# A change to a kernel

A Trainium2 kernel in Tile. Each change is traced through the code before it is run; then its result is given, and at the end why.

## The inputs

From the reference program:

~~~python
D_MODEL = 1024
BATCH = 1
SEQ = 1024
DEPTH = 2
D_MIX = 2 * D_MODEL
W_POOL = D_MIX // 4
W_FFT = D_MIX // 4
W_SSD = D_MIX // 4
W_ATTN = D_MIX - W_POOL - W_FFT - W_SSD
POOL_WINDOWS = (2, 4, 8, 16)
POOL_GC = W_POOL // len(POOL_WINDOWS)
SSD_HEAD_DIM = 64
SSD_HEADS = W_SSD // SSD_HEAD_DIM
SSD_GROUPS = 2
SSD_STATE = 128
CONV_K = 4
CONV_LEFT = 2
CONV_CH = W_SSD + 2 * SSD_GROUPS * SSD_STATE
CHUNK = 128
HEAD_DIM = 64
N_Q_HEADS = W_ATTN // HEAD_DIM
N_KV_HEADS = 2
Q_PER_KV = N_Q_HEADS // N_KV_HEADS
KV_W = N_KV_HEADS * HEAD_DIM
ROPE_AXIS_DIM = HEAD_DIM // 2
ROPE_THETA = 10000.0
GRID_W = 64
BLOCK_Q = CHUNK
N_META = 16
META_PAD = (-N_META) % CHUNK
NORM_EPS = 1e-6
SPLIT_SIZES = (W_POOL, W_POOL, W_FFT, W_FFT, CONV_CH, W_SSD, 2 * SSD_HEADS, W_ATTN, KV_W, KV_W, W_ATTN)
IN_COLS = sum(SPLIT_SIZES)
kernel_name = "hybrid_pool_fourier_ssd_gqa_encoder"
_drawn_inputs = setup_inputs
def setup_inputs(seed: int = 0) -> dict:
    key = jax.random.key(seed)
    ks = jax.random.split(key, 16)
    f32 = jnp.float32
    nrm = lambda k, shape, s: jax.random.normal(k, shape, f32) * s
    x = nrm(ks[0], (BATCH, SEQ, D_MODEL), 1.0)
    meta_tokens = nrm(ks[1], (N_META, D_MODEL), 1.0)
    norm_w = 1.0 + nrm(ks[2], (DEPTH, D_MODEL), 0.02)
    w_in = nrm(ks[3], (DEPTH, D_MODEL, IN_COLS), D_MODEL ** -0.5)
    w_out = nrm(ks[4], (DEPTH, D_MIX, D_MODEL), D_MIX ** -0.5)
    pool_w = nrm(ks[5], (DEPTH, len(POOL_WINDOWS), POOL_GC, POOL_GC), POOL_GC ** -0.5)
    pool_scale = 1.0 + nrm(ks[6], (DEPTH, W_POOL), 0.02)
    fourier_w = nrm(ks[7], (DEPTH, W_FFT, W_FFT), W_FFT ** -0.5)
    conv_w = nrm(ks[8], (DEPTH, CONV_K, CONV_CH), CONV_K ** -0.5)
    conv_b = nrm(ks[9], (DEPTH, CONV_CH), 0.02)
    dt0 = jnp.exp(jax.random.uniform(ks[10], (DEPTH, 2, SSD_HEADS), f32, np.log(1e-3), np.log(1e-1)))
    dt_bias = dt0 + jnp.log(-jnp.expm1(-dt0))
    a_log = jnp.log(jax.random.uniform(ks[11], (DEPTH, 2, SSD_HEADS), f32, 1.0, 16.0))
    d_skip = 1.0 + nrm(ks[12], (DEPTH, SSD_HEADS), 0.1)
    ssd_norm_w = 1.0 + nrm(ks[13], (DEPTH, W_SSD), 0.02)
    q_norm_w = 1.0 + nrm(ks[14], (DEPTH, HEAD_DIM), 0.02)
    k_norm_w = 1.0 + nrm(ks[15], (DEPTH, HEAD_DIM), 0.02)
    return {"x": x, "meta_tokens": meta_tokens, "norm_w": norm_w, "w_in": w_in, "w_out": w_out,
            "pool_w": pool_w, "pool_scale": pool_scale, "fourier_w": fourier_w,
            "conv_w": conv_w, "conv_b": conv_b, "dt_bias": dt_bias, "a_log": a_log,
            "d_skip": d_skip, "ssd_norm_w": ssd_norm_w, "q_norm_w": q_norm_w, "k_norm_w": k_norm_w}
def setup_inputs(seed=0):
    import zlib
    import numpy as np
    out = dict(_drawn_inputs(seed))
    spreads = {}
    factors = {'pool_scale': 8.0, 'conv_b': 2.744, 'ssd_norm_w': 4.53, 'q_norm_w': 8.0, 'k_norm_w': 8.0}
    for name, (base, spread) in spreads.items():
        noise = np.random.default_rng([zlib.crc32(name.encode()), seed]).standard_normal(out[name].shape)
        drawn = base * np.exp(spread * noise) if base else spread * noise
        out[name] = __import__('jax').numpy.asarray(drawn.astype(out[name].dtype))
    for name, factor in factors.items():
        out[name] = (out[name] * factor).astype(out[name].dtype)
    return out
~~~

## The kernel

This version passes the check below. Parts that the changes do not touch are left out, as marked.

~~~python
from contextlib import ExitStack
import numpy as np
import concourse.bass as bass
import concourse.tile as tile
from concourse import mybir
from concourse._compat import with_exitstack
F32 = mybir.dt.float32
F32R = mybir.dt.float32r
AF = mybir.ActivationFunctionType
ALU = mybir.AluOpType
AX = mybir.AxisListType
PSUM = bass.MemoryType.PSUM
DRAM = bass.MemoryType.DRAM
D = 1024
SEQ = 1024
NM = 16
L = NM + SEQ
DEPTH = 2
EPS = 1e-6
CH = [(0, 348), (348, 346), (694, 346)]
SLOT = 1056
QC = 104
NQ = L // QC
KT = 9
HALF = L // 2
KCH = [(0, 262), (262, 260)]
WINDOWS = (2, 4, 8, 16)
T_UP, T_GP, T_FA, T_FB, T_GF, T_XBC, T_Z, T_Q, T_K, T_V, T_GA = 0, 4, 8, 10, 12, 16, 24, 28, 32, 33, 34
NT = 38
V_NW, V_PS, V_CW, V_CB, V_SN, V_DS, V_QN, V_KN, V_DTB, V_AL = 0, 8, 12, 44, 52, 56, 60, 61, 62, 63
NV = 64
C_ID, C_BLK, C_MF, C_MB, C_RC, C_CN = 0, 128, 256, 360, 464, 464 + 96
NC = C_CN + 257
MARKS = []
@with_exitstack
def hybrid_trunk(ctx: ExitStack, tc: tile.TileContext, io, out, depth=DEPTH, taps=None):
    nc = tc.nc
    taps = taps or {}
    def tap(name, ap, idx=None):
        if name in taps:
            nc.sync.dma_start(taps[name] if idx is None else taps[name][idx], ap)
    const = ctx.enter_context(tc.tile_pool(name="const", bufs=1))
    bigp = ctx.enter_context(tc.tile_pool(name="bigp", bufs=1))
    wp = ctx.enter_context(tc.tile_pool(name="wp", bufs=2))
    smp = ctx.enter_context(tc.tile_pool(name="smp", bufs=2))
    psp = ctx.enter_context(tc.tile_pool(name="psp", bufs=2, space=PSUM))
    drp = ctx.enter_context(tc.tile_pool(name="drp", bufs=1, space=DRAM))
    ct = const.tile([128, NC], F32, name="ct")
    nc.sync.dma_start(ct, io["consts"])
    vecs = const.tile([128, DEPTH * NV], F32, name="vecs")
    nc.sync.dma_start(vecs, io["vecs"])
    ident = ct[:, C_ID:C_ID + 128]
    blk = ct[:, C_BLK:C_BLK + 128]
    ones = const.tile([128, 128], F32, name="ones")
    nc.vector.memset(ones, 1.0)
    epst = const.tile([128, 1], F32, name="epst")
    nc.vector.memset(epst, EPS)
    NBIG = 35
    uid = [0]
    def nm(s):
        uid[0] += 1
        return f"{s}{uid[0]}"
    def big(dt=F32):
        return bigp.tile([128, SLOT], dt, name=nm("big"), tag="big", bufs=NBIG)
    def sm(dt=F32):
        return smp.tile([128, 348], dt, name=nm("sm"), tag="sm", bufs=8)
    def ps(tag, bufs=2):
        return psp.tile([128, 512], F32, name=nm("ps"), tag=tag, bufs=bufs)
    def f(ap):
        return ap.bitcast(F32)
    def split(hi, lo, src):
        nc.scalar.copy(hi, src)
        nc.vector.tensor_tensor(lo, src, f(hi), op=ALU.subtract)
    def mm3(out_ps, ah, al, bh, bl, start, stop):
        nc.tensor.matmul(out_ps, ah, bh, start=start, stop=False)
        nc.tensor.matmul(out_ps, ah, bl, start=False, stop=False)
        nc.tensor.matmul(out_ps, al, bh, start=False, stop=stop)
    def rstd(ssum, cw, n):
        lt = sm()
        nc.scalar.activation(lt[:, :cw], ssum, AF.Ln, bias=epst, scale=1.0 / n)
        y = sm()
        nc.scalar.activation(y[:, :cw], lt[:, :cw], AF.Exp, scale=-0.5)
        u = sm()
        nc.scalar.activation(u[:, :cw], y[:, :cw], AF.Square)
        nc.vector.scalar_tensor_tensor(u[:, :cw], ssum, n * EPS, u[:, :cw], op0=ALU.add, op1=ALU.mult)
        nc.vector.tensor_scalar(u[:, :cw], u[:, :cw], -0.5 / n, 1.5, op0=ALU.mult, op1=ALU.add)
        nc.vector.tensor_tensor(y[:, :cw], y[:, :cw], u[:, :cw], op=ALU.mult)
        return y
    class S:
        pass
    def vec(l, col, n=1):
        return vecs[:, l * NV + col:l * NV + col + n]
    def prenorm(l, h):
        hh = [big(F32R) for _ in range(8)]
        hl = [big(F32R) for _ in range(8)]
        for c0, cw in CH:
            ss = ps("xx")
            for d in range(8):
                sq = sm()
                nc.scalar.activation(sq[:, :cw], h[d][:, c0:c0 + cw], AF.Square)
                nc.tensor.matmul(ss[:, :cw], ones, sq[:, :cw], start=(d == 0), stop=(d == 7))
            rs = rstd(ss[:, :cw], cw, D)
            for d in range(8):
                t = sm()
                nc.vector.scalar_tensor_tensor(t[:, :cw], h[d][:, c0:c0 + cw], vec(l, V_NW + d), rs[:, :cw], op0=ALU.mult, op1=ALU.mult)
                split(hh[d][:, c0:c0 + cw], hl[d][:, c0:c0 + cw], t[:, :cw])
        return hh, hl
    def wsplit(raw, kk, cols=128):
        wh = wp.tile([128, 8, 128], F32R, name=nm("wh"), tag="wh", bufs=2)
        wl = wp.tile([128, 8, 128], F32R, name=nm("wl"), tag="wl", bufs=2)
        split(wh[:, :kk, :cols], wl[:, :kk, :cols], raw)
        return wh, wl
    def wraw(src, kk, cols=128):
        w = wp.tile([128, 8, 128], F32, name=nm("wr"), tag="wr", bufs=2)
        nc.sync.dma_start(w[:, :kk, :cols], src)
        return w[:, :kk, :cols]
    def proj(s, w, evac, cols=128):
        wh, wl = w
        for ci, (c0, cw) in enumerate(CH):
            p = ps("mm")
            for k in range(8):
                mm3(p[:cols, :cw], wh[:, k, :cols], wl[:, k, :cols], s.hh[k][:, c0:c0 + cw], s.hl[k][:, c0:c0 + cw], k == 0, k == 7)
            evac(ci, c0, cw, p[:cols, :cw])
    def win(l, t):
        return wsplit(wraw(io["w1"][l, t], 8), 8)
    def proj_copy(s, w, off=0):
        t = big()
        proj(s, w, lambda ci, c0, cw, p: nc.scalar.copy(t[:, off + c0:off + c0 + cw], p))
        return t
    def spill(l, s, t0, n, key):
        dst = drp.tile([n, 128, L], F32, name=nm("gd"))
        s.gd[key] = dst
        for i in range(n):
            def evac(ci, c0, cw, p):
                t = sm()
                nc.scalar.copy(t[:, :cw], p)
                nc.sync.dma_start(dst[i, :, c0:c0 + cw], t[:, :cw])
            proj(s, win(l, t0 + i), evac)
            yield
    def gate(s, key, i):
        g = big()
        nc.sync.dma_start(g[:, :L], s.gd[key][i])
        return silu_(g)
    def silu_(t):
        nc.scalar.activation(t[:, :L], t[:, :L], AF.Silu)
        return t
    def outproj(l, g, mixed, src, dst, keep=None):
        mh = [big(F32R) for _ in range(4)]
# ... lines 149 to 153 left out
        for d in range(8):
# ... lines 155 to 158 left out
            if src is not None:
                nc.sync.dma_start(ht[:, :L], src(d))
            wh, wl = wsplit(wraw(io["w2"][l, g, d], 4), 4)
            for c0, cw in CH:
                p = ps("mm")
                for k in range(4):
                    mm3(p[:, :cw], wh[:, k], wl[:, k], mh[k][:, c0:c0 + cw], ml[k][:, c0:c0 + cw], k == 0, k == 3)
                nc.vector.tensor_tensor(ht[:, c0:c0 + cw], ht[:, c0:c0 + cw], p[:, :cw], op=ALU.add)
            if dst is not None:
                nc.sync.dma_start(dst(d), ht[:, dst.c0:L] if hasattr(dst, "c0") else ht[:, :L])
            yield
    def pool_group(l, s, g):
        w = WINDOWS[g]
        u = big()
        nc.vector.memset(u[:, 0:8], 0.0)
        nc.vector.memset(u[:, 8 + L:16 + L], 0.0)
        proj(s, win(l, T_UP + g), lambda ci, c0, cw, p: nc.scalar.copy(u[:, 8 + c0:8 + c0 + cw], p))
        yield
        gt = gate(s, "p", g)
        yield
        pw = sm()[:, :128]
        nc.sync.dma_start(pw, io["pool_w"][l, g])
        pws = sm(F32R)
        pwh, pwl = pws[:, :128], pws[:, 128:256]
        split(pwh, pwl, pw)
        cur, m = u, 1
        while m < w:
            nxt = big()
            if m == 1:
                a, b = 1, 0
                lo, n = 1, L + 15
            else:
                a, b = m // 2, -(m // 2)
                lo, n = m, L + 16 - 2 * m
            nc.gpsimd.tensor_tensor(nxt[:, lo:lo + n], cur[:, lo - (1 if m == 1 else m // 2):lo - (1 if m == 1 else m // 2) + n], cur[:, lo + (0 if m == 1 else m // 2):lo + (0 if m == 1 else m // 2) + n], op=ALU.add)
            cur, m = nxt, 2 * m
        dh, dl = big(F32R), big(F32R)
        rc = ct[:, C_RC + 24 * g:C_RC + 24 * g + 24]
        e0, e1 = w // 2, w // 2 - 1
# ... lines 198 to 201 left out
        for c0, cw in CH:
            d = sm()
            nc.vector.scalar_tensor_tensor(d[:, :cw], cur[:, 8 + c0:8 + c0 + cw], 1.0 / w, u[:, 8 + c0:8 + c0 + cw], op0=ALU.mult, op1=ALU.subtract)
            split(dh[:, c0:c0 + cw], dl[:, c0:c0 + cw], d[:, :cw])
            p = ps("xx")
            mm3(p[:, :cw], pwh, pwl, dh[:, c0:c0 + cw], dl[:, c0:c0 + cw], True, True)
            nc.vector.scalar_tensor_tensor(o[:, c0:c0 + cw], p[:, :cw], vec(l, V_PS + g), gt[:, c0:c0 + cw], op0=ALU.mult, op1=ALU.mult)
        s.mix[g] = o
        yield
    def fft_tables(l, s):
        cc = big()
        nc.sync.dma_start(cc[:, :1026], io["cc"])
        cN = ct[0:1, C_CN:C_CN + 257]
        t = [big() for _ in range(4)]
        a = [t[i][:, 0:512] for i in range(4)]
        nc.vector.memset(t[2][0:1, 0:512], 0.0)
        wn = t[3][0:1, 512:1024]
        nc.sync.dma_start(a[0], io["fw"][l, 0])
        nc.sync.dma_start(a[1], io["fw"][l, 1])
        nc.sync.dma_start(t[2][1:128, 0:512], io["fw"][l, 2, 1:128])
        nc.sync.dma_start(a[3], io["fw"][l, 3])
        nc.sync.dma_start(wn, io["fw"][l, 2, 0:1])
        we = [t[0][:, 512:1024], t[1][:, 512:1024]]
        wo = [a[2], a[3]]
        for i in range(2):
            nc.vector.tensor_tensor(we[i], a[i], a[2 + i], op=ALU.add)
            nc.vector.tensor_tensor(wo[i], a[i], a[2 + i], op=ALU.subtract)
        s.m1, s.m2 = [], []
        for c in range(2):
            p = ps("xx")
            for m in range(2):
                nc.tensor.matmul(p, cc[:, m * 257 + c * 128:m * 257 + c * 128 + 128], we[m], start=(m == 0), stop=False)
            nc.tensor.matmul(p, cN[:, c * 128:c * 128 + 128], wn, start=False, stop=True)
            o = big(F32R)
            split(o[:, 0:512], o[:, 512:1024], p)
            s.m1.append(o)
        for c in range(2):
            p = ps("xx")
            for m in range(2):
                nc.tensor.matmul(p, cc[:, 514 + m * 256 + c * 128:514 + m * 256 + c * 128 + 128], wo[m], start=(m == 0), stop=(m == 1))
            o = big(F32R)
            split(o[:, 0:512], o[:, 512:1024], p)
            s.m2.append(o)
        p = ps("xx")
        for m in range(2):
            nc.tensor.matmul(p[0:1, :], cc[:, m * 257 + 256:m * 257 + 257], we[m], start=(m == 0), stop=False)
        nc.tensor.matmul(p[0:1, :], cN[:, 256:257], wn, start=False, stop=True)
        s.mn = big(F32R)[0:1, :1024]
        split(s.mn[:, 0:512], s.mn[:, 512:1024], p[0:1, :])
        yield
    def fft_proj(l, s):
        s.fe, s.fo = [], []
        for i in range(2):
            a = wraw(io["w1"][l, T_FA + i], 8)
            b = wraw(io["w1"][l, T_FB + i], 8)
            e_, o_ = big(), big()
            e = e_[:, :1024].rearrange("p (k c) -> p k c", c=128)
# ... lines 259 to 262 left out
                nc.vector.tensor_copy(e[:, :, 0:1], a[:, :, 0:1])
                nc.vector.tensor_copy(o[:, :, 0:1], b[:, :, 0:1])
            for kind, w in ((0, e), (1, o)):
                u = proj_copy(s, wsplit(w, 8))
                fo = big()
                if kind == 0:
                    nc.vector.tensor_copy(fo[:, 0:HALF + 1], u[:, 0:HALF + 1])
                    nc.vector.tensor_tensor(fo[:, 1:HALF], u[:, 1:HALF], u[:, HALF + 1:L][:, ::-1], op=ALU.add)
                else:
                    nc.vector.memset(fo[:, 0:1], 0.0)
                    nc.vector.tensor_tensor(fo[:, 1:HALF], u[:, 1:HALF], u[:, HALF + 1:L][:, ::-1], op=ALU.subtract)
# ... lines 274 to 301 left out
    def fft_outer(l, s):
        y = [big() for _ in range(4)]
        for ki, (k0, kw) in enumerate(KCH):
# ... lines 305 to 309 left out
            for d in range(4):
                pa, pb = ps("xx"), ps("xx")
                for kind, p in ((0, pa), (1, pb)):
                    u = (s.uc, s.us)[kind]
                    for n in range(5):
                        nn = min(128, HALF + 1 - kind - n * 128)
                        mm3(p[:, :kw], u[n][:nn, d * 128:d * 128 + 128], u[n][:nn, 512 + d * 128:512 + d * 128 + 128],
                            tab[n][:nn, 524 * kind:524 * kind + kw], tab[n][:nn, 524 * kind + 262:524 * kind + 262 + kw], n == 0, n == 4)
                a = sm()
                nc.scalar.copy(a[:, :kw], pa[:, :kw])
                w = min(kw, HALF + 1 - k0)
                nc.vector.tensor_tensor(y[d][:, k0:k0 + w], a[:, :w], pb[:, :w], op=ALU.subtract)
                r0 = 1 if k0 == 0 else 0
                r1 = min(kw, HALF - k0)
                nc.vector.tensor_tensor(y[d][:, L - k0 - r1 + 1:L - k0 - r0 + 1][:, ::-1], a[:, r0:r1], pb[:, r0:r1], op=ALU.add)
                yield
        s.fy = y
    def fft_mix(l, s):
        for d in range(4):
            nc.vector.tensor_tensor(s.fy[d][:, :L], s.fy[d][:, :L], gate(s, "f", d)[:, :L], op=ALU.mult)
        yield
    def qk_chunk(l, s, wcol, c0, cw, p):
        raw = sm()
        nc.scalar.copy(raw[:, :cw], p)
        sq = sm()
        nc.scalar.activation(sq[:, :cw], raw[:, :cw], AF.Square)
        ss = ps("xx")
        nc.tensor.matmul(ss[:, :cw], blk, sq[:, :cw], start=True, stop=True)
        rs = rstd(ss[:, :cw], cw, 64)
        nc.vector.scalar_tensor_tensor(raw[:, :cw], raw[:, :cw], vec(l, wcol), rs[:, :cw], op0=ALU.mult, op1=ALU.mult)
        sw = sm()
        nc.vector.stream_shuffle(sw[:, :cw], raw[:, :cw], [i ^ 1 for i in range(32)])
        nc.gpsimd.tensor_tensor(raw[:, :cw], raw[:, :cw], s.cos[:, c0:c0 + cw], op=ALU.mult)
        nc.vector.tensor_tensor(sw[:, :cw], sw[:, :cw], s.sin[:, c0:c0 + cw], op=ALU.mult)
        nc.vector.tensor_tensor(raw[:, :cw], raw[:, :cw], sw[:, :cw], op=ALU.add)
        return raw
    def att_kv(l, s):
        s.cos, s.sin = big(), big()
        nc.sync.dma_start(s.cos[:, :L], io["cosT"])
        nc.sync.dma_start(s.sin[:, :L], io["sinT"])
        s.k1 = [big(F32R) for _ in range(2)]
        s.k3 = [big(F32R) for _ in range(2)]
        for v in range(2):
            nc.vector.memset(f(s.k3[v])[64:65, :L], 1.0)
        def evac(ci, c0, cw, p):
            r = qk_chunk(l, s, V_KN, c0, cw, p)
            cs = slice(c0, c0 + cw)
            for v in range(2):
                src = r[64 * v:64 * v + 64, :cw]
                nc.scalar.copy(s.k1[v][0:64, cs], src)
                nc.scalar.copy(s.k1[v][64:128, cs], src)
                nc.vector.tensor_tensor(s.k3[v][0:64, cs], src, f(s.k1[v])[64 * v:64 * v + 64, cs], op=ALU.subtract)
        proj(s, win(l, T_K), evac)
        yield
        vt = proj_copy(s, win(l, T_V))
        s.vt = [big(F32R)[:, :1024].rearrange("p (k v c) -> p k v c", v=2, c=128) for _ in range(3)]
        for k0 in range(0, KT, 4):
            kn = min(4, KT - k0)
            rows = 128 if k0 < 8 else L - 1024
            p = ps("xx")
            for k in range(kn):
                nc.tensor.transpose(p[:rows, k * 128:k * 128 + 128], vt[:, (k0 + k) * 128:(k0 + k) * 128 + rows], ident)
            pv = p[:rows, :kn * 128].rearrange("p (k v c) -> p k v c", v=2, c=64)
            for v in range(2):
                hi = s.vt[k0 // 4][:rows, 0:kn, v, 0:64]
                lo = s.vt[k0 // 4][:rows, 0:kn, v, 64:128]
                split(hi, lo, pv[:, :, v])
        yield
    def att_q(l, s, t):
        s1 = [big(F32R) for _ in range(2)]
        def evac(ci, c0, cw, p):
            r = qk_chunk(l, s, V_QN, c0, cw, p)
            cs = slice(c0, c0 + cw)
            for e in range(2):
                src = r[64 * e:64 * e + 64, :cw]
                hi = s1[e][64 * e:64 * e + 64, cs]
                nc.scalar.copy(hi, src)
                nc.vector.tensor_tensor(s1[e][64 - 64 * e:128 - 64 * e, cs], src, f(hi), op=ALU.subtract)
        proj(s, win(l, T_Q + t), evac)
        s.s1[t] = s1
        yield
    def att_max(l, s, t):
        s1, k1 = s.s1[t], s.k1[t // 2]
        mx = wp.tile([128, KT, 2, 3], F32, name=nm("mx"), tag="mx", bufs=2)
        nc.vector.memset(mx[:, KT - 1], 0.0)
        for e in range(2):
            for q in range(KT):
                qn = min(128, L - q * 128)
                for ci, (c0, cw) in enumerate(CH):
                    p = ps("sc")
                    nc.tensor.matmul(p[:qn, :cw], s1[e][:, q * 128:q * 128 + qn], k1[:, c0:c0 + cw], start=True, stop=True)
                    nc.vector.tensor_reduce(mx[:qn, q, e, ci:ci + 1], p[:qn, :cw], axis=AX.X, op=ALU.max)
                yield
        mneg = wp.tile([128, KT, 2], F32, name=nm("mneg"), tag="mneg", bufs=2)
        nc.vector.tensor_reduce(mneg, mx, axis=AX.X, op=ALU.max, negate=True)
        row = big(F32R)
        for q0 in range(0, KT, 4):
            p = ps("xx")
            n = 0
            for q in range(q0, min(q0 + 4, KT)):
                qn = min(128, L - q * 128)
                nc.tensor.transpose(p[:2, n:n + qn], mneg[:qn, q, :], ident[:qn, :qn])
                n += qn
            nc.scalar.copy(row[:2, q0 * 128:q0 * 128 + n], p[:2, :n])
        s.q2[t] = []
        for e in range(2):
            q2 = big(F32R)
            nc.gpsimd.dma_start(q2[0:64, :L], s1[e][64 * e:64 * e + 64, :L])
            nc.gpsimd.dma_start(q2[64:65, :L], row[e:e + 1, :L])
            s.q2[t].append(q2)
        yield
    def att_main(l, s, t):
        v = t // 2
        s1, q2, k1, k3 = s.s1[t], s.q2[t], s.k1[v], s.k3[v]
        o = big()
        for c0, cw in CH:
            cs = slice(c0, c0 + cw)
            sums = None
            for e in range(2):
                r = slice(64 * e, 64 * e + 64)
                pv = ps("pv")
                acc = wp.tile([128, 348], F32, name=nm("acc"), tag="acc", bufs=2)
                first = None
                for k in range(KT):
                    kn = min(128, L - k * 128)
                    kr = slice(k * 128, k * 128 + kn)
                    p = ps("sc")
                    nc.tensor.matmul(p[:kn, :cw], k1[:, kr], s1[e][:, cs], start=True, stop=False)
                    nc.tensor.matmul(p[:kn, :cw], k3[0:65, kr], q2[e][0:65, cs], start=False, stop=True)
                    pf = wp.tile([128, 348], F32, name=nm("pf"), tag="pf", bufs=3)
                    ph = wp.tile([128, 348], F32R, name=nm("ph"), tag="ph", bufs=3)
                    pl = wp.tile([128, 348], F32R, name=nm("pl"), tag="pl", bufs=3)
                    nc.scalar.activation(pf[:kn, :cw], p[:kn, :cw], AF.Exp, scale=0.125)
                    nc.scalar.activation(ph[:kn, :cw], p[:kn, :cw], AF.Exp, scale=0.125)
                    nc.vector.tensor_tensor(pl[:kn, :cw], pf[:kn, :cw], f(ph)[:kn, :cw], op=ALU.subtract)
                    nc.tensor.matmul(pv[:, :cw], s.vt[k // 4][:kn, k % 4, v, :], ph[:kn, :cw], start=(k == 0), stop=False)
                    nc.tensor.matmul(pv[:, :cw], s.vt[k // 4][:kn, k % 4, v, :], pl[:kn, :cw], start=False, stop=(k == KT - 1))
                    if k == 0:
                        first = pf
                    elif k == 1:
                        nc.gpsimd.tensor_tensor(acc[:, :cw], first[:, :cw], pf[:, :cw], op=ALU.add)
                    else:
                        nc.gpsimd.tensor_tensor(acc[:kn, :cw], acc[:kn, :cw], pf[:kn, :cw], op=ALU.add)
                if sums is None:
                    sums = ps("xx")
                nc.tensor.matmul(sums[r, :cw], ones[:, :64], acc[:, :cw], start=True, stop=True)
                top = sm()
                nc.scalar.copy(top[r, :cw], pv[0:64, :cw])
                nc.vector.tensor_tensor(o[r, cs], top[r, :cw], pv[64:128, :cw], op=ALU.add)
                yield
            ri = sm()
            nc.vector.reciprocal(ri[:, :cw], sums[:, :cw])
            nc.vector.tensor_tensor(o[:, cs], o[:, cs], ri[:, :cw], op=ALU.mult)
        g = silu_(proj_copy(s, win(l, T_GA + t)))
        nc.vector.tensor_tensor(o[:, :L], o[:, :L], g[:, :L], op=ALU.mult)
        s.mix[12 + t] = o
        yield
    def ssd_dt(l, s):
        raw = wp.tile([128, 8, 128], F32, name=nm("wr"), tag="wr", bufs=2)
        nc.sync.dma_start(raw[:, :, :40], io["wdt"][l])
        x = big()
        proj(s, wsplit(raw[:, :, :40], 8, 40),
             lambda ci, c0, cw, p: nc.scalar.activation(x[:40, c0:c0 + cw], p, AF.Identity, bias=vec(l, V_DTB)[:40]), cols=40)
        e, u, dt = big(), big(), big()
        R = slice(0, 40)
        nc.scalar.activation(e[R, :L], x[R, :L], AF.Abs)
# ... lines 476 to 479 left out
        nc.vector.tensor_tensor(u[R, :L], u[R, :L], e[R, :L], op=ALU.subtract)
        nc.vector.scalar_tensor_tensor(dt[R, :L], x[R, :L], 0.0, u[R, :L], op0=ALU.max, op1=ALU.add)
        a = wp.tile([40, 1], F32, name=nm("a"), tag="a", bufs=1)
        nc.scalar.activation(a, vec(l, V_AL)[R], AF.Exp)
# ... lines 484 to 494 left out
        ce = wp.tile([40, NQ], F32, name=nm("ce"), tag="ce", bufs=1)
# ... lines 496 to 503 left out
        dec = wp.tile([40, NQ], F32, name=nm("dec"), tag="dec", bufs=1)
        nc.scalar.activation(dec, ce, AF.Exp)
        csd = drp.tile([NQ, 2, 8, QC], F32, name=nm("csd"))
        ecd = drp.tile([NQ, 2, 8, QC], F32, name=nm("ecd"))
        ded = drp.tile([2, 8, NQ], F32, name=nm("ded"))
# ... lines 509 to 513 left out
        s.decb = wp.tile([128, 2, 8, NQ], F32, name=nm("decb"), tag="decb", bufs=1)
        nc.sync.dma_start(s.decb, ded.rearrange("a r q -> (a r q)").partition_broadcast(128))
        s.tok = []
        for q in range(NQ):
# ... lines 518 to 521 left out
            nc.tensor.transpose(p[:QC, o:o + 104], t1[:104, q * QC:(q + 1) * QC], ident[:104, :104])
            nc.tensor.transpose(p[:QC, o + 104:o + 144], dt[:40, q * QC:(q + 1) * QC], ident[:40, :40])
            if q % 3 == 2 or q == NQ - 1:
                n = q - base + 1
                if base % 6 == 0:
                    t = big()
                o = 432 * (base // 3 % 2)
                nc.scalar.copy(t[:QC, o:o + n * 144], p[:QC, :n * 144])
                s.tok += [t[:QC, o + 144 * i:o + 144 * i + 144] for i in range(n)]
        yield
    def ssd_conv(l, s, t):
        x = big()
        nc.vector.memset(x[:, 0:2], 0.0)
        nc.vector.memset(x[:, 2 + L:4 + L], 0.0)
        proj(s, win(l, T_XBC + t), lambda ci, c0, cw, p: nc.scalar.copy(x[:, 2 + c0:2 + c0 + cw], p))
        y = big()
        nc.vector.tensor_scalar(y[:, :L], x[:, 0:L], vec(l, V_CW + t), vec(l, V_CB + t), op0=ALU.mult, op1=ALU.add)
        for j in range(1, 4):
            nc.vector.scalar_tensor_tensor(y[:, :L], x[:, j:j + L], vec(l, V_CW + 8 * j + t), y[:, :L], op0=ALU.mult, op1=ALU.add)
        s.xbc[t] = silu_(y)
        yield
    def ssd_tok(s, q):
        qs = slice(q * QC, (q + 1) * QC)
        px = ps("sc")
        for j in range(4):
            nc.tensor.transpose(px[:QC, j * 128:j * 128 + 128], s.xbc[j][:, qs], ident)
        pb = ps("xx")
        for g in range(2):
            nc.tensor.transpose(pb[:QC, g * 128:g * 128 + 128], s.xbc[4 + g][:, qs], ident)
        bt = sm()[:QC, :256]
        nc.scalar.copy(bt, pb[:QC, :256])
        return px, bt
    def hv(ap):
        return ap.rearrange("p (j a c) -> p j a c", a=2, c=64)
    def ssd_state(s, i, q, px, bt, st, xw):
        w = s.tok[q][:, 64 + 32 * i:72 + 32 * i].rearrange("p (a j) -> p j a", j=4)
        for a in range(2):
            nc.vector.tensor_tensor(hv(xw)[:, :, a], hv(px[:QC])[:, :, a], w[:, :, a].unsqueeze(2).broadcast_to([QC, 4, 64]), op=ALU.mult)
        p = ps("pv")
# ... lines 561 to 570 left out
        return new
    def ssd_off(s, i, q, st, tag, e):
        qs = slice(q * QC, (q + 1) * QC)
        p = ps(tag)
        for j in range(4):
            nc.tensor.matmul(p[:, j * QC:(j + 1) * QC], st[:, j * 128:j * 128 + 128], s.xbc[6 + j // 2][:, qs], start=True, stop=True)
        e = e[:, :4 * QC].rearrange("p (j t) -> p j t", t=QC)
        for a in range(2):
            nc.sync.dma_start(e[64 * a:64 * a + 64], s.ecd[q, i, 4 * a:4 * a + 4].partition_broadcast(64))
        return p[:, :4 * QC].rearrange("p (j t) -> p j t", t=QC), e
    def ssd_bwd(l, s):
        s.y = [big() for _ in range(4)]
        s.st = [big(), big()]
        st = None
# ... lines 585 to 598 left out
        st = None
# ... lines 600 to 651 left out
    def ssd_z(l, s):
        for j in range(4):
            s.z.append(gate(s, "z", j))
        yield
    def ssd_fin(l, s):
        for c0, cw in CH:
            cs = slice(c0, c0 + cw)
            ss = ps("xx")
            for j in range(4):
                nc.vector.scalar_tensor_tensor(s.y[j][:, cs], s.xbc[j][:, cs], vec(l, V_DS + j), s.y[j][:, cs], op0=ALU.mult, op1=ALU.add)
                nc.vector.tensor_tensor(s.y[j][:, cs], s.y[j][:, cs], s.z[j][:, cs], op=ALU.mult)
                sq = sm()
                nc.scalar.activation(sq[:, :cw], s.y[j][:, cs], AF.Square)
                nc.tensor.matmul(ss[:, :cw], ones, sq[:, :cw], start=(j == 0), stop=(j == 3))
            rs = rstd(ss[:, :cw], cw, 512)
            for j in range(4):
                nc.vector.scalar_tensor_tensor(s.y[j][:, cs], s.y[j][:, cs], vec(l, V_SN + j), rs[:, :cw], op0=ALU.mult, op1=ALU.mult)
        yield
    def run(*gens, mark=None):
        if MARKS is not None and mark:
            MARKS.append((mark, len(nc.cur_bb.bb.instructions)))
        for g in gens:
            for _ in g:
                pass
    def weave(a, b, na=1, nb=1):
        a, b = iter(a), iter(b)
        la = lb = True
        while la or lb:
            for _ in range(na):
                if la and next(a, StopIteration) is StopIteration:
                    la = False
            for _ in range(nb):
                if lb and next(b, StopIteration) is StopIteration:
                    lb = False
            yield
    def chain(*gens):
        for g in gens:
            yield from g
    def dsrc(t):
        return lambda d: t[d * 128:(d + 1) * 128, :]
    h = [big() for _ in range(8)]
    for d in range(8):
        nc.sync.dma_start(h[d][:, :L], io["xT"][d * 128:(d + 1) * 128, :])
    hsrc = dsrc(io["xT"])
    for l in range(depth):
        s = S()
        s.mix, s.s1, s.q2, s.xbc, s.z, s.gd = {}, {}, {}, {}, [], {}
        s.hh, s.hl = prenorm(l, h)
        for d in range(8):
            tap(f"hn{l}", f(s.hh[d])[:, :L], d)
        run(att_kv(l, s), att_q(l, s, 0), mark="kvq")
        att = chain(att_max(l, s, 0), att_q(l, s, 1), att_main(l, s, 0), att_max(l, s, 1), att_q(l, s, 2), att_main(l, s, 1),
                    att_max(l, s, 2), att_q(l, s, 3), att_main(l, s, 2), att_max(l, s, 3), att_main(l, s, 3))
        run(weave(att, chain(spill(l, s, T_GP, 4, "p"), spill(l, s, T_GF, 4, "f"), spill(l, s, T_Z, 4, "z")), 8, 1), mark="att")
        d0 = drp.tile([D, L], F32, name=nm("hd"))
        d1 = drp.tile([D, L], F32, name=nm("hd"))
        for t in range(4):
            tap(f"mix{l}", s.mix[12 + t][:, :L], 12 + t)
        run(outproj(l, 3, [s.mix[12 + t] for t in range(4)], hsrc, dsrc(d0)), mark="out att")
        run(*[pool_group(l, s, g) for g in range(4)], mark="pool")
        for t in range(4):
            tap(f"mix{l}", s.mix[t][:, :L], t)
        run(outproj(l, 0, [s.mix[t] for t in range(4)], dsrc(d0), dsrc(d1)), mark="out pool")
        run(fft_proj(l, s), mark="fft proj")
        run(ssd_dt(l, s), mark="dt")
        run(*[ssd_conv(l, s, t) for t in range(8)], mark="conv")
        run(fft_tables(l, s), fft_inner(l, s), mark="fft inner")
        run(fft_outer(l, s), mark="fft outer")
        run(fft_mix(l, s), mark="fft mix")
        for t in range(4):
            tap(f"mix{l}", s.fy[t][:, :L], 4 + t)
        run(ssd_bwd(l, s), mark="bwd")
        run(ssd_fwd(l, s), mark="fwd")
        h = [big() for _ in range(8)]
        run(outproj(l, 1, s.fy, dsrc(d1), None, h), mark="out fft")
        run(ssd_z(l, s), ssd_fin(l, s), mark="fin")
        for t in range(4):
            tap(f"mix{l}", s.y[t][:, :L], 8 + t)
        if l < depth - 1:
            d2 = drp.tile([D, L], F32, name=nm("hd"))
# ... lines 732 to 737 left out
def _rnd12(x):
    b = np.ascontiguousarray(x, np.float32).view(np.uint32).astype(np.uint64)
    b = (b + 0x7FF + ((b >> 12) & 1)) & 0xFFFFF000
    return b.astype(np.uint32).view(np.float32)
def _constants():
# ... lines 743 to 746 left out
    i = np.arange(QC)
    c[:QC, C_MF:C_MF + QC] = i[None, :] >= i[:, None]
    c[:QC, C_MB:C_MB + QC] = i[None, :] <= i[:, None]
    for g, w in enumerate(WINDOWS):
        for t in range(w // 2):
            c[:, C_RC + 24 * g + t] = f32(w) / f32(t + w // 2)
        e1 = w // 2 - 1
        for t in range(e1):
            c[:, C_RC + 24 * g + 12 + t] = f32(w) / f32(e1 - t + w // 2)
    sc = 1.0 / np.sqrt(float(L) * 512.0)
    m = np.arange(257)
    ang = 2 * np.pi / 512 * ((m[:, None] * m[None, :]) % 512)
    cm, sn = np.cos(ang) * sc, np.sin(ang) * sc
    c[0, C_CN:C_CN + 257] = cm[256]
    cc = np.concatenate([cm[:128], cm[128:256], sn[:128, :256], sn[128:256, :256]], 1).astype(f32)
    n = np.arange(640)
    k = np.arange(522)
    ang = 2 * np.pi / L * ((n[:, None] * k[None, :]) % L)
    dl = np.zeros((2, 5, 128, 1048), f32)
    for kind, tab in ((0, np.cos(ang)), (1, np.sin(ang))):
        tab = np.where(n[:, None] <= HALF, tab, 0.0)
        hi = _rnd12(tab)
        lo = _rnd12(tab - hi)
        for ki, (k0, kw) in enumerate(KCH):
            for p, part in ((0, hi), (1, lo)):
                o = 524 * kind + 262 * p
                dl[ki, :, :, o:o + kw] = part[:, k0:k0 + kw].reshape(5, 128, kw)
    rows = np.repeat(np.arange(16, dtype=f32), 64)
    cols = np.tile(np.arange(64, dtype=f32), 16)
# ... lines 776 to 778 left out
    ang = np.concatenate([rows[:, None] * freqs, cols[:, None] * freqs], 1).astype(f32).astype(np.float64)
    cos, sin = np.cos(ang), np.sin(ang)
    cosT = np.repeat(cos, 2, 1).T
    sinT = np.stack([-sin, sin], 2).reshape(L, 64).T
    cosT = np.ascontiguousarray(np.tile(cosT, (2, 1)), f32)
    sinT = np.ascontiguousarray(np.tile(sinT, (2, 1)), f32)
    return {"consts": c, "cc": cc, "dl": dl, "cosT": cosT, "sinT": sinT}
def _layout(i):
    a = {k: np.asarray(v) for k, v in i.items()}
    w_in = a["w_in"]
    o_up, o_gp, o_uf, o_gf, o_x, o_z, o_dt, o_q, o_k, o_v, o_ga = 0, 512, 1024, 1536, 2048, 3072, 3584, 3600, 4112, 4240, 4368
    starts = [o_up + 128 * t for t in range(4)] + [o_gp + 128 * t for t in range(4)]
    cols = [np.arange(s0, s0 + 128) for s0 in starts]
    cols += [o_uf + np.arange(128), o_uf + 128 + np.arange(128)]
    cols += [o_uf + np.r_[256, np.arange(511, 384, -1)], o_uf + np.arange(384, 256, -1)]
    starts = [o_gf + 128 * t for t in range(4)] + [o_x + 128 * t for t in range(8)] + [o_z + 128 * t for t in range(4)]
    starts += [o_q + 128 * t for t in range(4)] + [o_k, o_v] + [o_ga + 128 * t for t in range(4)]
    cols += [np.arange(s0, s0 + 128) for s0 in starts]
    cols = np.concatenate(cols)
    w1 = w_in[:, :, cols].reshape(DEPTH, 8, 128, NT, 128).transpose(0, 3, 2, 1, 4)
    perm = np.array([0, 2, 4, 6, 1, 3, 5, 7])
    r40 = np.concatenate([perm] * 4 + [8 + perm])
    wdt = w_in[:, :, o_dt + r40].reshape(DEPTH, 8, 128, 40).transpose(0, 2, 1, 3)
    w2 = a["w_out"].reshape(DEPTH, 4, 4, 128, 8, 128).transpose(0, 1, 4, 3, 2, 5)
    fw = a["fourier_w"]
    rows = np.concatenate([np.arange(256), [256], np.arange(511, 384, -1), np.arange(384, 256, -1)])
    fw = fw[:, rows].reshape(DEPTH, 4, 128, 512)
    r128 = np.resize(r40, 128)
    v = []
    for l in range(DEPTH):
        col = lambda x: x.reshape(-1, 128).T
        v += [col(a["norm_w"][l]), col(a["pool_scale"][l]), col(a["conv_w"][l].reshape(-1)), col(a["conv_b"][l]),
              col(a["ssd_norm_w"][l]), col(np.repeat(a["d_skip"][l], 64)), col(np.tile(a["q_norm_w"][l], 2)), col(np.tile(a["k_norm_w"][l], 2)),
              a["dt_bias"][l].reshape(-1)[r128][:, None], a["a_log"][l].reshape(-1)[r128][:, None]]
    xT = np.concatenate([a["meta_tokens"], a["x"][0]], 0).T
    r = {"xT": xT, "w1": w1, "wdt": wdt, "w2": w2, "fw": fw, "pool_w": a["pool_w"], "vecs": np.concatenate(v, 1)}
    r.update(_constants())
    return {k: np.ascontiguousarray(x) for k, x in r.items()}
def kernel(**inputs):
    import concourse.bacc as _bacc
    from concourse.bass_utils import run_bass_kernel_spmd as _run
    arrays = _layout(inputs)
    nc = _bacc.Bacc("TRN2", target_bir_lowering=False, num_devices=1)
    io = {k: nc.dram_tensor(k, v.shape, mybir.dt.from_np(v.dtype), kind="ExternalInput").ap() for k, v in arrays.items()}
    out = nc.dram_tensor("out", (D, SEQ), F32, kind="ExternalOutput").ap()
    with tile.TileContext(nc) as tc:
        hybrid_trunk(tc, io, out)
    r = _run(nc, [arrays], core_ids=[0])
    return np.ascontiguousarray(r.results[0]["out"].T)[None]
~~~

## The check

Each version is built for the chip and then run in the instruction-level simulator with its race detector on. The run must end, and the outputs must be finite and agree with the reference within bounds. A version can fail by a data race, a semaphore race, a deadlock, NaN or inf, wrong values, a read of memory that it has not written, or a refusal by the build. The simulator fills memory that was never written with NaN and refuses most reads of bytes that still belong to an earlier tile. Tile gives a tile its slot at its first write; tiles of one tag take their slots in the order in which the code first writes them, while other ready work may be reordered; a deadlock over slots is found when the kernel is built.

## Change 1, to the kernel above

~~~diff
--- before.py
+++ after.py
@@ -1,4 +1,5 @@
 from contextlib import ExitStack
+from itertools import islice
 import numpy as np
 import concourse.bass as bass
 import concourse.tile as tile
@@ -55,15 +56,16 @@
     nc.vector.memset(ones, 1.0)
     epst = const.tile([128, 1], F32, name="epst")
     nc.vector.memset(epst, EPS)
-    NBIG = 35
+    NBIG = 32
     uid = [0]
     def nm(s):
         uid[0] += 1
         return f"{s}{uid[0]}"
     def big(dt=F32):
         return bigp.tile([128, SLOT], dt, name=nm("big"), tag="big", bufs=NBIG)
-    def sm(dt=F32):
-        return smp.tile([128, 348], dt, name=nm("sm"), tag="sm", bufs=8)
+    SMB = {"n": 6, "q": 5, "s": 2, "a": 3}
+    def sm(tag="n", dt=F32):
+        return smp.tile([128, 348], dt, name=nm("sm"), tag="sm" + tag, bufs=SMB[tag])
     def ps(tag, bufs=2):
         return psp.tile([128, 512], F32, name=nm("ps"), tag=tag, bufs=bufs)
     def f(ap):
@@ -75,12 +77,12 @@
         nc.tensor.matmul(out_ps, ah, bh, start=start, stop=False)
         nc.tensor.matmul(out_ps, ah, bl, start=False, stop=False)
         nc.tensor.matmul(out_ps, al, bh, start=False, stop=stop)
-    def rstd(ssum, cw, n):
-        lt = sm()
+    def rstd(ssum, cw, n, tag="n"):
+        lt = sm(tag)
         nc.scalar.activation(lt[:, :cw], ssum, AF.Ln, bias=epst, scale=1.0 / n)
-        y = sm()
+        y = sm(tag)
         nc.scalar.activation(y[:, :cw], lt[:, :cw], AF.Exp, scale=-0.5)
-        u = sm()
+        u = sm(tag)
         nc.scalar.activation(u[:, :cw], y[:, :cw], AF.Square)
         nc.vector.scalar_tensor_tensor(u[:, :cw], ssum, n * EPS, u[:, :cw], op0=ALU.add, op1=ALU.mult)
         nc.vector.tensor_scalar(u[:, :cw], u[:, :cw], -0.5 / n, 1.5, op0=ALU.mult, op1=ALU.add)
@@ -121,21 +123,22 @@
             for k in range(8):
                 mm3(p[:cols, :cw], wh[:, k, :cols], wl[:, k, :cols], s.hh[k][:, c0:c0 + cw], s.hl[k][:, c0:c0 + cw], k == 0, k == 7)
             evac(ci, c0, cw, p[:cols, :cw])
+            yield
     def win(l, t):
         return wsplit(wraw(io["w1"][l, t], 8), 8)
     def proj_copy(s, w, off=0):
         t = big()
-        proj(s, w, lambda ci, c0, cw, p: nc.scalar.copy(t[:, off + c0:off + c0 + cw], p))
+        yield from proj(s, w, lambda ci, c0, cw, p: nc.scalar.copy(t[:, off + c0:off + c0 + cw], p))
         return t
     def spill(l, s, t0, n, key):
         dst = drp.tile([n, 128, L], F32, name=nm("gd"))
         s.gd[key] = dst
         for i in range(n):
             def evac(ci, c0, cw, p):
-                t = sm()
+                t = sm("s")
                 nc.scalar.copy(t[:, :cw], p)
                 nc.sync.dma_start(dst[i, :, c0:c0 + cw], t[:, :cw])
-            proj(s, win(l, t0 + i), evac)
+            yield from proj(s, win(l, t0 + i), evac)
             yield
     def gate(s, key, i):
         g = big()
@@ -172,13 +175,13 @@
         u = big()
         nc.vector.memset(u[:, 0:8], 0.0)
         nc.vector.memset(u[:, 8 + L:16 + L], 0.0)
-        proj(s, win(l, T_UP + g), lambda ci, c0, cw, p: nc.scalar.copy(u[:, 8 + c0:8 + c0 + cw], p))
+        yield from proj(s, win(l, T_UP + g), lambda ci, c0, cw, p: nc.scalar.copy(u[:, 8 + c0:8 + c0 + cw], p))
         yield
         gt = gate(s, "p", g)
         yield
         pw = sm()[:, :128]
         nc.sync.dma_start(pw, io["pool_w"][l, g])
-        pws = sm(F32R)
+        pws = sm(dt=F32R)
         pwh, pwl = pws[:, :128], pws[:, 128:256]
         split(pwh, pwl, pw)
         cur, m = u, 1
@@ -263,7 +266,7 @@
                 nc.vector.tensor_copy(e[:, :, 0:1], a[:, :, 0:1])
                 nc.vector.tensor_copy(o[:, :, 0:1], b[:, :, 0:1])
             for kind, w in ((0, e), (1, o)):
-                u = proj_copy(s, wsplit(w, 8))
+                u = yield from proj_copy(s, wsplit(w, 8))
                 fo = big()
                 if kind == 0:
                     nc.vector.tensor_copy(fo[:, 0:HALF + 1], u[:, 0:HALF + 1])
@@ -329,15 +332,15 @@
             nc.vector.tensor_tensor(s.fy[d][:, :L], s.fy[d][:, :L], gate(s, "f", d)[:, :L], op=ALU.mult)
         yield
     def qk_chunk(l, s, wcol, c0, cw, p):
-        raw = sm()
+        raw = sm("q")
         nc.scalar.copy(raw[:, :cw], p)
-        sq = sm()
+        sq = sm("q")
         nc.scalar.activation(sq[:, :cw], raw[:, :cw], AF.Square)
         ss = ps("xx")
         nc.tensor.matmul(ss[:, :cw], blk, sq[:, :cw], start=True, stop=True)
-        rs = rstd(ss[:, :cw], cw, 64)
+        rs = rstd(ss[:, :cw], cw, 64, "q")
         nc.vector.scalar_tensor_tensor(raw[:, :cw], raw[:, :cw], vec(l, wcol), rs[:, :cw], op0=ALU.mult, op1=ALU.mult)
-        sw = sm()
+        sw = sm("q")
         nc.vector.stream_shuffle(sw[:, :cw], raw[:, :cw], [i ^ 1 for i in range(32)])
         nc.gpsimd.tensor_tensor(raw[:, :cw], raw[:, :cw], s.cos[:, c0:c0 + cw], op=ALU.mult)
         nc.vector.tensor_tensor(sw[:, :cw], sw[:, :cw], s.sin[:, c0:c0 + cw], op=ALU.mult)
@@ -359,9 +362,9 @@
                 nc.scalar.copy(s.k1[v][0:64, cs], src)
                 nc.scalar.copy(s.k1[v][64:128, cs], src)
                 nc.vector.tensor_tensor(s.k3[v][0:64, cs], src, f(s.k1[v])[64 * v:64 * v + 64, cs], op=ALU.subtract)
-        proj(s, win(l, T_K), evac)
-        yield
-        vt = proj_copy(s, win(l, T_V))
+        yield from proj(s, win(l, T_K), evac)
+        yield
+        vt = yield from proj_copy(s, win(l, T_V))
         s.vt = [big(F32R)[:, :1024].rearrange("p (k v c) -> p k v c", v=2, c=128) for _ in range(3)]
         for k0 in range(0, KT, 4):
             kn = min(4, KT - k0)
@@ -385,13 +388,16 @@
                 hi = s1[e][64 * e:64 * e + 64, cs]
                 nc.scalar.copy(hi, src)
                 nc.vector.tensor_tensor(s1[e][64 - 64 * e:128 - 64 * e, cs], src, f(hi), op=ALU.subtract)
-        proj(s, win(l, T_Q + t), evac)
+        yield from proj(s, win(l, T_Q + t), evac)
         s.s1[t] = s1
         yield
     def att_max(l, s, t):
         s1, k1 = s.s1[t], s.k1[t // 2]
         mx = wp.tile([128, KT, 2, 3], F32, name=nm("mx"), tag="mx", bufs=2)
         nc.vector.memset(mx[:, KT - 1], 0.0)
+        s.q2[t] = [big(F32R) for _ in range(2)]
+        for e in range(2):
+            nc.gpsimd.dma_start(s.q2[t][e][0:64, :L], s1[e][64 * e:64 * e + 64, :L])
         for e in range(2):
             for q in range(KT):
                 qn = min(128, L - q * 128)
@@ -400,23 +406,19 @@
                     nc.tensor.matmul(p[:qn, :cw], s1[e][:, q * 128:q * 128 + qn], k1[:, c0:c0 + cw], start=True, stop=True)
                     nc.vector.tensor_reduce(mx[:qn, q, e, ci:ci + 1], p[:qn, :cw], axis=AX.X, op=ALU.max)
                 yield
-        mneg = wp.tile([128, KT, 2], F32, name=nm("mneg"), tag="mneg", bufs=2)
-        nc.vector.tensor_reduce(mneg, mx, axis=AX.X, op=ALU.max, negate=True)
-        row = big(F32R)
+        mneg = wp.tile([128, KT, 33], F32, name=nm("mneg"), tag="mneg", bufs=2)
+        nc.vector.memset(mneg, 0.0)
+        for e in range(2):
+            nc.vector.tensor_reduce(mneg[:, :, 32 * e], mx[:, :, e], axis=AX.X, op=ALU.max, negate=True)
         for q0 in range(0, KT, 4):
             p = ps("xx")
             n = 0
             for q in range(q0, min(q0 + 4, KT)):
                 qn = min(128, L - q * 128)
-                nc.tensor.transpose(p[:2, n:n + qn], mneg[:qn, q, :], ident[:qn, :qn])
+                nc.tensor.transpose(p[:33, n:n + qn], mneg[:qn, q, :], ident[:qn, :qn])
                 n += qn
-            nc.scalar.copy(row[:2, q0 * 128:q0 * 128 + n], p[:2, :n])
-        s.q2[t] = []
-        for e in range(2):
-            q2 = big(F32R)
-            nc.gpsimd.dma_start(q2[0:64, :L], s1[e][64 * e:64 * e + 64, :L])
-            nc.gpsimd.dma_start(q2[64:65, :L], row[e:e + 1, :L])
-            s.q2[t].append(q2)
+            for e in range(2):
+                nc.scalar.copy(s.q2[t][e][64:65, q0 * 128:q0 * 128 + n], p[32 * e:32 * e + 1, :n])
         yield
     def att_main(l, s, t):
         v = t // 2
@@ -450,17 +452,18 @@
                         nc.gpsimd.tensor_tensor(acc[:, :cw], first[:, :cw], pf[:, :cw], op=ALU.add)
                     else:
                         nc.gpsimd.tensor_tensor(acc[:kn, :cw], acc[:kn, :cw], pf[:kn, :cw], op=ALU.add)
+                    yield
                 if sums is None:
                     sums = ps("xx")
                 nc.tensor.matmul(sums[r, :cw], ones[:, :64], acc[:, :cw], start=True, stop=True)
-                top = sm()
+                top = sm("a")
                 nc.scalar.copy(top[r, :cw], pv[0:64, :cw])
                 nc.vector.tensor_tensor(o[r, cs], top[r, :cw], pv[64:128, :cw], op=ALU.add)
                 yield
-            ri = sm()
+            ri = sm("a")
             nc.vector.reciprocal(ri[:, :cw], sums[:, :cw])
             nc.vector.tensor_tensor(o[:, cs], o[:, cs], ri[:, :cw], op=ALU.mult)
-        g = silu_(proj_copy(s, win(l, T_GA + t)))
+        g = silu_((yield from proj_copy(s, win(l, T_GA + t))))
         nc.vector.tensor_tensor(o[:, :L], o[:, :L], g[:, :L], op=ALU.mult)
         s.mix[12 + t] = o
         yield
@@ -468,7 +471,7 @@
         raw = wp.tile([128, 8, 128], F32, name=nm("wr"), tag="wr", bufs=2)
         nc.sync.dma_start(raw[:, :, :40], io["wdt"][l])
         x = big()
-        proj(s, wsplit(raw[:, :, :40], 8, 40),
+        yield from proj(s, wsplit(raw[:, :, :40], 8, 40),
              lambda ci, c0, cw, p: nc.scalar.activation(x[:40, c0:c0 + cw], p, AF.Identity, bias=vec(l, V_DTB)[:40]), cols=40)
         e, u, dt = big(), big(), big()
         R = slice(0, 40)
@@ -533,7 +536,7 @@
         x = big()
         nc.vector.memset(x[:, 0:2], 0.0)
         nc.vector.memset(x[:, 2 + L:4 + L], 0.0)
-        proj(s, win(l, T_XBC + t), lambda ci, c0, cw, p: nc.scalar.copy(x[:, 2 + c0:2 + c0 + cw], p))
+        yield from proj(s, win(l, T_XBC + t), lambda ci, c0, cw, p: nc.scalar.copy(x[:, 2 + c0:2 + c0 + cw], p))
         y = big()
         nc.vector.tensor_scalar(y[:, :L], x[:, 0:L], vec(l, V_CW + t), vec(l, V_CB + t), op0=ALU.mult, op1=ALU.add)
         for j in range(1, 4):
@@ -673,17 +676,15 @@
         for g in gens:
             for _ in g:
                 pass
-    def weave(a, b, na=1, nb=1):
-        a, b = iter(a), iter(b)
-        la = lb = True
-        while la or lb:
-            for _ in range(na):
-                if la and next(a, StopIteration) is StopIteration:
-                    la = False
-            for _ in range(nb):
-                if lb and next(b, StopIteration) is StopIteration:
-                    lb = False
-            yield
+    def weave(*streams):
+        st = [[iter(g), n, 0] for g, n in streams]
+        while st:
+            x = min(st, key=lambda x: (x[2] + 0.5) / x[1])
+            x[2] += 1
+            if next(x[0], StopIteration) is StopIteration:
+                st.remove(x)
+            else:
+                yield
     def chain(*gens):
         for g in gens:
             yield from g
@@ -699,10 +700,11 @@
         s.hh, s.hl = prenorm(l, h)
         for d in range(8):
             tap(f"hn{l}", f(s.hh[d])[:, :L], d)
-        run(att_kv(l, s), att_q(l, s, 0), mark="kvq")
-        att = chain(att_max(l, s, 0), att_q(l, s, 1), att_main(l, s, 0), att_max(l, s, 1), att_q(l, s, 2), att_main(l, s, 1),
-                    att_max(l, s, 2), att_q(l, s, 3), att_main(l, s, 2), att_max(l, s, 3), att_main(l, s, 3))
-        run(weave(att, chain(spill(l, s, T_GP, 4, "p"), spill(l, s, T_GF, 4, "f"), spill(l, s, T_Z, 4, "z")), 8, 1), mark="att")
+        run(att_kv(l, s), att_q(l, s, 0), att_max(l, s, 0), mark="kvq")
+        fill = chain(spill(l, s, T_GP, 4, "p"), spill(l, s, T_GF, 4, "f"), spill(l, s, T_Z, 4, "z"))
+        for t in range(4):
+            side = [att_q(l, s, t + 1), att_max(l, s, t + 1)] if t < 3 else []
+            run(weave((att_main(l, s, t), 64), (chain(*side), 24), (islice(fill, 12), 12)), mark=f"att{t}")
         d0 = drp.tile([D, L], F32, name=nm("hd"))
         d1 = drp.tile([D, L], F32, name=nm("hd"))
         for t in range(4):
~~~

### Trace

1. The diff, hunk by hunk.
 - Import: `islice`.
 - `NBIG` goes from 35 to 32. The single `sm` tag (8 slots) becomes `smn` 6, `smq` 5, `sms` 2, `sma` 3.
 - `rstd` takes a tag.
 - `proj` yields after each chunk. `proj_copy`, `spill`, `pool_group`, `fft_proj`, `att_kv`, `att_q`, `ssd_dt` and `ssd_conv` use `yield from`.
 - `pws` is now `sm(dt=F32R)`, and `qk_chunk` uses tag `q`.
 - `att_max` creates the `q2` tiles early and fills rows 0:64 by DMA. `mneg` becomes [128, 9, 33], and `row` is replaced by ScalarE copies into row 64.
 - `att_main` yields per `k` and uses tag `a`.
 - `weave` becomes proportional over several streams. The driver runs `att_main(t)` beside `att_q(t+1)`, `att_max(t+1)` and 12 steps of `fill`.

2. `mneg` operands. `memset(mneg, 0.0)` writes all 33 columns, and the reduces then fill columns 0 and 32. `mx` for q=8 is zeroed first, and only 16 rows are rewritten. The transpose gives `p[:33, n:n + qn]`. Row `e` lies at partition 32*e, the copy goes to partition 64, and both starts are on quadrant boundaries. Is any byte read unwritten? For q=8, `mneg[:16, 8, :]` was written by the memset. Row 64 columns are 0..511, 512..1023 and 1024..1039, which covers `:L`. This closes.

3. SBUF space, in bytes per partition, rounding each tile to 32. Three big slots fewer give -12672. The `sm` slots go from 8 to 16 of 1408, +11264. `mneg` goes from 2×96 to 2×1216, +2240. The net is +832. The printed sum is: constants 4352, big 32×4224 = 135168, wh/wl/wr 24576, acc 2816, pf/ph/pl 12672, mx 448, mneg 2432, the small dt tiles 800, `sm` 22528. That makes 205792, against about 208 KiB (212992), the usable figure the Trainium skill's SBUF page gives for trn2. Tiles on omitted lines are not counted; nothing printed exceeds the limit.

4. Tag `smq` with 5 slots and six tiles per chunk: raw, sq, lt, y, u, sw. `sw` needs a slot while raw lives; sq is free after the `blk` matmul and lt after the second activation. Must slots rotate strictly? In the passing `prenorm`, y, u, t0..t5 fill eight slots and t6 is written while reading y. Strict rotation would stall there, so any freed slot serves. `smq` closes. `sma`: top, top, ri make three. `sms`: one at a time.

5. Weave steps. `att_main` yields 2×3×10 + 3 + 1 = 64. The side yields 4 + 18 + 1 = 23. `fill` gives 12 = three projections of 4, so no fill projection is open between two `t`. Tag `wh` has 2 slots: can three projections be open? `att_q` occupies side steps 0..3, and the GA projection occupies `att_main` steps 60..63. Fill overlaps each of these, never both at once, so two are open at most. This closes.

6. Tag `xx`, 2 slots. `sums` spans from the end of e=0 to `reciprocal`. The side's transposes sit in side step 22, key 22.5/24 = 0.9375. `att_main` step 59, which writes the last `sums`, has key 59.5/64 = 0.930 and comes first. So copies waiting for a `q2` slot cannot starve a later `sums`. This closes for `xx`.

7. Tag `big`, 32 slots. Live throughout attention: hh 8, hl 8, cos and sin 2, k1 2, k3 2, `s.vt` 3 = 25. `h` is dead after `prenorm`, since `hsrc` rereads DRAM, and the `vt` copy dies after its transposes.
 At t=0: s1_0 2 and q2_0 2 make 29; s1_1 (side step 0) makes 31; `o` of t=0 makes 32. q2_1 finds no slot, and its DMA waits until `att_main(0)`'s last matmuls free s1_0 and q2_0. The score matmuls of `att_max(1)` do not read q2_1, and the loop needs no further big tile. This drains.

8. At t=1, the middle trip. Held at the start: 25, `s.mix[12]` 1, s1_1 2, q2_1 2 = 30. g of t=0 is gone after its multiply. Order: `att_main` step 0 (key 0.008), then side step 0 (key 0.021), where `att_q(2)` evacuates chunk 0 and first-writes both s1_2 tiles: 32. `att_main` step 9 (key 9.5/64 = 0.148) runs `nc.vector.tensor_tensor(o[r, cs], top[r, :cw], pv[64:128, :cw], op=ALU.add)`, the first write of the new `o`: a 33rd tile.

9. Can anything be released to admit `o`?
 - s1_1, q2_1, k1[0] and k3[0] need all of `att_main(1)`. Its `pv` tag has 2 slots, and each is freed only by the add into `o`, so the third `pv` cannot start.
 - s.vt is read by every later `att_main`.
 - cos and sin are read by `att_q(3)`, whose projection comes after the GA projection in tag `mm` (2 slots), and GA's evacuation into `g` comes after `o`.
 - hh and hl are read by the GA projection, whose `g` comes after `o`.
 - s1_2 must wait for q2_2 and `att_main(2)`. q2_2 is first written at side step 4 (key 0.1875), after `o`.
 - `s.mix[12]` waits for `outproj`, whose own big tiles come later.
 Every holder waits on `o`. Reordering cannot help, because first writes of one tag keep code order.

10. Would 35 slots have hidden this? The old t=1 sequence also reaches 33 (25 + 1 + 4 + 2 + 1), so the passing kernel fitted and the new count does not. The figure agrees with the constants.

11. Lines of `_constants`, `fft_inner`, `fft_outer`, `fft_proj`, `outproj`, `pool_group`, `ssd_bwd`, `ssd_dt`, `ssd_fwd`, `ssd_state` and the driver are left out, and none is judged. Later phases under 32 slots and 6 `smn` slots cannot be counted and are not needed.

12. Weighing. Operands, PSUM tags and weight slots close. The slot cycle in `big` at layer 0, t=1 holds on every schedule and is met when the kernel is built, before any value is computed. The forecast is a deadlock over slots.

Verdict before the run: it deadlocks (chance of passing: 6 in 100).

### Result

The version deadlocked.

~~~text
DeadlockException: Deadlock detected!
Tile a4237_19470 (needed by I-19471, InstActivation from kernel.py::486) is waiting for a slot of tag 'a' of pool 'wp' (bufs=1); all of that tag's slots are held by a1862_8065.
Tile mx2535_12157 (needed by I-12158, InstMemset from kernel.py::397) is waiting for a slot of tag 'mx' of pool 'wp' (bufs=2); all of that tag's slots are held by mx1040_4096, mx674_2699.
Tile mneg2592_12325 (needed by I-12326, InstMemset from kernel.py::410) is waiting for a slot of tag 'mneg' of pool 'wp' (bufs=2); all of that tag's slots are held by mneg1307_5021, mneg941_3624.
Tile big587_2339 (needed by I-2673, InstTensorTensor from kernel.py::461) is waiting for a slot of tag 'big' of pool 'bigp' (bufs=32); all of that tag's slots are held by big10_97, big11_98, big125_567, big126_568, big127_569, big12_99, big13_100, big14_101, big15_102, big16_103, big17_104, big18_105, big19_106, big20_107, big21_108, big221_942, big228_956, big229_957, big22_109, big23_110, big24_111, big310_1305, big311_1306, big594_2353, big595_2354, big85_310, big86_311, big87_314, big88_315, big89_316, big90_317, big9_96.
Tile ps721_2860 (needed by I-2871, InstMatmult from kernel.py::447) is waiting for a slot of tag 'pv' of pool 'psp' (bufs=2); all of that tag's slots are held by ps588_2340, ps664_2674.
Tile ph740_2910 (needed by I-2913, InstActivation from kernel.py::445) is waiting for a slot of tag 'ph' of pool 'wp' (bufs=3); all of that tag's slots are held by ph725_2866, ph729_2877, ph733_2889.
Tile ps752_2965 (needed by I-2966, InstMatmult from kernel.py::406) is waiting for a slot of tag 'sc' of pool 'psp' (bufs=2); all of that tag's slots are held by ps738_2906, ps748_2953.
Tile wh982_3834 (needed by I-3836, InstTensorCopy from kernel.py::74) is waiting for a slot of tag 'wh' of pool 'wp' (bufs=2); all of that tag's slots are held by wh947_3651, wh963_3754.
[cut]
~~~

## Trying a fix

Steps 8 and 9 found this fault. `big587_2339`, needed by I-2673, is the t=1 `o`; all 32 `big` slots are held, among them `big594_2353` and `big595_2354`, the two s1_2 tiles. `NBIG = 32` set it off. The message is cut. A repair must free one slot; the third `s.vt` tile uses only 256 columns.

~~~diff
--- before.py
+++ after.py
@@ -366,5 +366,6 @@
         yield
         vt = yield from proj_copy(s, win(l, T_V))
-        s.vt = [big(F32R)[:, :1024].rearrange("p (k v c) -> p k v c", v=2, c=128) for _ in range(3)]
+        s.vt = [big(F32R)[:, :1024].rearrange("p (k v c) -> p k v c", v=2, c=128) for _ in range(2)]
+        s.vt.append(wp.tile([128, 1, 2, 128], F32R, name=nm("vt"), tag="vt", bufs=1))
         for k0 in range(0, KT, 4):
             kn = min(4, KT - k0)
~~~

The standing count drops to 24. At t=1, `o` makes 32. At t=2, s1_3 makes 32; `att_q(3)` then frees `cos` and `sin` before `o`. Later q2 tiles may wait for `att_main`, as at t=0, and `g` follows them. The new tile adds 1024 bytes, for a printed total of 206816. Left-out tiles and later phases under 32 `big` and 6 `smn` slots remain the risk, moderate because their printed counts stay near or below 31. Chance of passing: 77 in 100.

The patched version passed the check.

The pass confirms that 32 slots suffice once the third `s.vt` tile has its own tag; the patched version was not run on a chip. The patch cures the fault for the check, keeps the weave and costs 1024 bytes. "must free one slot" is too strong: `NBIG = 33`, at 210016 printed bytes, would add a slot instead, though that was not run and the left-out tiles must fit beside it. "s1_3 makes 32" is false: `k1[0]` and `k3[0]` end with `att_main(1)`, so 30. Later-phase counts rest partly on left-out lines.

## Why change 1 failed

The rule, as the check states it, is that a tile takes its slot at its first write, in code order within a tag. A first write that finds every slot held by tiles whose last readers stand behind it can never be served. Before the change the count in attention peaked at 33, at t=1, under 35 slots, and that margin protected these lines.

On a chip. The build stops while the instructions are being ordered, so no program exists and nothing reaches a chip.

The trace in hindsight. Steps 8 and 9 decided it, and they hold. Step 7's "Live throughout attention" is too wide: `k1[0]` and `k3[0]` end with `att_main(1)`, and `cos` and `sin` with `att_q(3)`, so the 25 holds for t=0 and t=1, which is all that the argument needs. Step 9's list of holders leaves out `k1[1]` and `k3[1]`, `big88_315` and `big90_317` in the message; both are read until `att_main(3)`, which also stands behind the t=1 `o`, so its conclusion is unchanged. Step 7's claim that t=0 drains is borne out, since the stall is met with a later `o`, while `big221`, likely the finished `o` of t=0, is held. Step 10's 33 for the old order at t=1 is right. Step 3's 205792 bytes recounts correctly from the printed tiles; the pass of the patched version, at 206816 printed bytes, shows that the left-out tiles fit as well. That pass also agrees with step 4's `smq` count and settles what step 11 left unjudged: the later phases fit in 32 `big` and 6 `smn` slots.

To carry over. When the `bufs` of a tag is cut, or the code that first writes its tiles is reordered or interleaved, list the tiles in order of first write and count the live ones at each, for a middle trip as well as the first. A write that exceeds the count deadlocks if every holder's last reader stands behind it.
